# Two-layer trunk: gated convolution and pooling mixer, then biased attention

A Trainium2 kernel in raw Bass, and a series of changes to it. Each change is traced through the code, then its result is given.

The kernel streams 49 weight units through the four slots of `raw`. Units in `NATIVE` are multiplied in fp32 against `H`; every other unit is cut into `w_hi` by the scalar engine and `w_lo` by the vector engine, in a ring of three slots, and multiplied as three partial products. Units 0 and 1 run on `H` before the RMS division and their results are scaled later, while `over_rms` rewrites `H` in place for the units that follow. The vector engine threads convolution taps, window sums and gates between the cuts, and the second layer adds per-head attention. Counting semaphores such as `unit_done`, `hi_cut`, `lo_cut`, `h_ready` and `hlo_ready` order the engines.

## The inputs

The reference program's inputs, by name, type and shape:

~~~text
x: float32 [1, 256, 1024]
norm0_g: float32 [1, 1024]
w_in0: float32 [1, 1024, 5120]
pool_w: float32 [1, 4, 256, 256]
pool_scale: float32 [1, 1024]
conv_w: float32 [1, 31, 1024]
conv_b: float32 [1, 1024]
cnorm_g: float32 [1, 1024]
cnorm_b: float32 [1, 1024]
w_out0: float32 [1, 2048, 1024]
norm1_g: float32 [1, 1024]
w_in1: float32 [1, 1024, 4096]
q_norm_g: float32 [1, 64]
k_norm_g: float32 [1, 64]
w_out1: float32 [1, 1024, 1024]
~~~

## The kernel

This version passes the check below. Parts that the changes do not touch are left out, as marked.

~~~python
from contextlib import ExitStack
import concourse.bass as bass
from concourse import mybir
F32 = mybir.dt.float32
F32R = mybir.dt.float32r
ALU = mybir.AluOpType
ACT = mybir.ActivationFunctionType
AX_X = mybir.AxisListType.X
P = 128
S = 256
D = 1024
KD = D // P
TT = S // P
HEADS, DH = 16, 64
TAPS = 31
PAD = TAPS - 1
EPS = 1e-6
UNIT = 2048
UC = UNIT // KD
WINDOWS = (2, 4, 8, 16)
APAD = 16
FAR = 1.0e30
BG = [2 * i for i in range(4)]
BV = [2 * i + 1 for i in range(4)]
A = [8 + g for g in range(4)]
ZB = [12 + i for i in range(4)]
PW = 16
ZA = [17 + i for i in range(4)]
OA = [21 + i for i in range(4)]
OB = [25 + i for i in range(4)]
Z1 = [29 + i for i in range(4)]
KU = [33 + 3 * j for j in range(4)]
QU = [34 + 3 * j for j in range(4)]
VU = [35 + 3 * j for j in range(4)]
O1 = [45 + i for i in range(4)]
NU = 49
NATIVE = frozenset((3, 5, 7, 9, 11, 13, 15, 17, 19))
WARM = 20
RAW = 4
CUT = 3
G0, PS, CB, CG, CBETA, G1 = (8 * i for i in range(6))
GQ, GK = 48, 49
CW = 50
NV = CW + KD * TAPS
IC = 0
DIST = IC + 4 * 15
IDN = DIST + 384
QSC = IDN + P
NC = QSC + KD
def cut_index(n):
    return sum(1 for m in range(n) if m not in NATIVE)
CUTS = [n for n in range(NU) if n not in NATIVE]
STEPS = 24
CUT_HI_AT, CUT_LO_AT = 2, 5
SUM_AT, NORM_AT = 0, 4
KT_AT, QT_AT = 15, STEPS + 1
def head_steps(j):
    gap, to_turn, to_values, first = (6, 7, 10, 4) if j < 3 else (4, 6, 9, 3)
    scores = [gap * i + first for i in range(4)]
    return scores, [s + to_turn for s in scores], [s + to_values for s in scores]
TAPS_PER_SLOT = 11
CONV_GROUPS = ((0, 1), (2, 3), (4, 5, 6))
CONV_PE = 7
CONV_CUT = 16
CONV_ORDER = [(c, k) for group in CONV_GROUPS for k in range(TAPS) for c in group]
EARLY = (BG[0], BV[0]), (Z1[0], Z1[1])
def hybrid_trunk(nc, xT, w, vec, const, out):
    with ExitStack() as ctx:
        def sb(name, shape, dt=F32):
            return ctx.enter_context(nc.sbuf_tensor(name, shape, dt))
        def sem(name):
            return ctx.enter_context(nc.semaphore(name))
        raw = sb("raw", [P, RAW, UNIT])
        w_hi = sb("w_hi", [P, CUT, UNIT], F32R)
        w_lo = sb("w_lo", [P, CUT, UNIT], F32R)
        X = sb("X", [P, KD, S])
        H = sb("H", [P, KD, S])
# ... lines 78 to 80 left out
        ya_lo = sb("ya_lo", [P, KD, S], F32R)
        yb_hi = sb("yb_hi", [P, KD, S], F32R)
        yb_lo = sb("yb_lo", [P, KD, S], F32R)
        SQ = sb("SQ", [P, 2, 2 * S])
        root = sb("root", [P, S])
        rinv = sb("rinv", [P, S])
        V_ = sb("params", [P, NV])
        C_ = sb("consts", [P, NC])
# ... lines 89 to 96 left out
        def part(n):
            nonlocal at
            v = scratch[:, at:at + n]
            at += n
            return v
        U = part(KD * (PAD + S)).rearrange("p (c t) -> p c t", c=KD)
        V = part(KD * S).rearrange("p (c t) -> p c t", c=KD)
        SZ = part(2 * KD * S).rearrange("p (c t) -> p c t", c=2 * KD)
        YP = part(KD * S).rearrange("p (c t) -> p c t", c=KD)
        SG = part(2 * S)
        AP = part(2 * (APAD + S)).rearrange("p (c t) -> p c t", c=2)
        W1 = part(2 * (APAD + S)).rearrange("p (c t) -> p c t", c=2)
        W2 = part(2 * (APAD + S)).rearrange("p (c t) -> p c t", c=2)
        FX = part(2 * 15).rearrange("p (c t) -> p c t", c=2)
# ... lines 111 to 130 left out
        bank = [ctx.enter_context(nc.psum_tensor(f"bank{i}", [P, 512], F32)) for i in range(8)]
        TR, SC, PV = bank[4], (bank[5], bank[6]), bank[7]
# ... lines 133 to 162 left out
        def squares(group, m):
            if group == 1 and m >= 2:
                return (W1, W2)[m % 2].rearrange("p c t -> p (c t)")[:, 0:2 * S]
            return SQ[:, m % 2, :]
        def column(c, n=1):
            return V_[:, c:c + n]
        def halves(t, slot, half):
            return t[:, slot, half * (UNIT // 2):(half + 1) * (UNIT // 2)]
        @block.sync
        def _(sp):
            for i in range(2):
                sp.dma_start(X[:, 4 * i:4 * i + 4, :], xT[:, 4 * i:4 * i + 4, :]).then_inc(x_in[i], 16)
            for n in range(NU):
                m = n - RAW
                if m >= 0:
                    if m in NATIVE:
                        sp.wait_ge(unit_done, m + 1)
                    else:
                        sp.wait_ge(lo_cut, 2 * cut_index(m) + 2)
# ... lines 182 to 189 left out
        def _(pool):
# ... lines 191 to 208 left out
            for r in range(8):
                pool.wait_ge(qk_ss, r + 1)
                nc.gpsimd.tensor_scalar(sr[:, r % 2, :], ss[:, r % 2, :], EPS, None, ALU.add).then_inc(qk_sr, 1)
                pool.wait_ge(qk_sr, r + 1)
                nc.gpsimd.tensor_tensor(si[:, r % 2, :], sr[:, r % 2, :], mhalf[:, :], ALU.pow).then_inc(qk_si, 1)
        @block.scalar
        def _(act):
            def cut_hi(n):
                if n >= NU or n in NATIVE:
                    return
                s = cut_index(n)
                act.wait_ge(raw_in[n % RAW], 16 * (n // RAW + 1))
                if s >= CUT:
                    act.wait_ge(unit_done, CUTS[s - CUT] + 1)
                for half in range(2):
                    nc.scalar.copy(halves(w_hi, s % CUT, half), halves(raw, n % RAW, half)).then_inc(hi_cut, 1)
            def square(group, m, source):
                if m >= 2 and group != 1:
                    act.wait_ge(sq_used, 3 * group + m - 1)
                elif m < 2 and group >= 1:
                    act.wait_ge(rms_sum, group)
                nc.scalar.activation(squares(group, m), source[:, 2 * m:2 * m + 2, :], ACT.Square).then_inc(sq_ready, 1)
            def take_root(source, n):
                act.wait_ge(rms_sum, n)
                nc.scalar.activation(root[:, :], source[:, 0:S], ACT.Sqrt, bias=eps[:, 0:1]).then_inc(root_ready, 1)
            def high_h(step, m):
                act.wait_ge(h_ready, 4 * step + m + 1)
                to = h_hi if step % 2 else ya_hi
                nc.scalar.copy(to[:, 2 * m:2 * m + 2, :], H[:, 2 * m:2 * m + 2, :]).then_inc(hhi_ready, 1)
            def late_gate(layer, i, dst, func, done):
                act.wait_ge(late, 2 * layer + i + 1)
                nc.scalar.activation(dst, dst, func).then_inc(done, 1)
            act.dma_start(V_[:, :], vec).then_inc(vec_in, 16)
# ... lines 242 to 255 left out
            for n in range(1, OA[0] + 1):
                cut_hi(n + 2)
                if n - 1 in ZA:
                    i = n - 1 - ZA[0]
                    act.wait_ge(ya_ready, i + 1)
                    nc.scalar.copy(ya_hi[:, 2 * i:2 * i + 2, :], SZ[:, 2 * i:2 * i + 2, :]).then_inc(yahi_ready, 1)
                if n in ZB:
                    g = n - ZB[0]
                    act.wait_ge(pooled, g + 1)
                    nc.scalar.copy(yb_hi[:, 2 * g:2 * g + 2, :], YP[:, 2 * g:2 * g + 2, :]).then_inc(phi_ready, 1)
                if n in BG:
                    i = n // 2
                    act.wait_ge(unit_done, n + 1)
                    if i >= 1:
                        act.wait_ge(u_ready, i)
                    nc.scalar.activation(SG[:, :], bank[n % 4][:, :], ACT.Sigmoid).then_inc(sig_ready, 1)
                if n in A:
                    g = n - A[0]
                    act.wait_ge(unit_done, n + 1)
                    if g == 0:
                        act.wait_ge(pads_set, 3)
                    else:
                        act.wait_ge(pooled, g)
                    nc.scalar.copy(AP[:, :, APAD:APAD + S],
                                   bank[n % 4][:, :].rearrange("p (c t) -> p c t", c=2)).then_inc(a_ready, 1)
                if n in ZB or n in ZA:
                    i = n - ZB[0] if n in ZB else n - ZA[0]
                    c = (KD if n in ZB else 0) + 2 * i
                    act.wait_ge(unit_done, n + 1)
                    nc.scalar.activation(SZ[:, c:c + 2, :], bank[n % 4][:, :].rearrange("p (c t) -> p c t", c=2),
                                         ACT.Silu).then_inc(sz_ready, 1)
                if n == A[3]:
                    act.wait_ge(conv_done, 2)
                    nc.scalar.activation(V[:, CONV_PE, :], bank[5][:, 0:S], ACT.Identity,
                                         bias=column(CB + CONV_PE)).then_inc(conv_out, 1)
                if n == PW:
                    act.wait_ge(unit_done, n + 1)
                    act.wait_ge(plo_ready, 4)
                    for e in range(KD):
                        nc.scalar.mul(YP[:, e, :], bank[4 + e // 2][:, S * (e % 2):S * (e % 2) + S],
                                      column(PS + e)).then_inc(yp_ready, 1)
            cut_hi(OA[0] + 3)
            for m in range(4):
                act.wait_ge(centred, m + 1)
                square(1, m, V)
            cut_hi(OB[0])
            take_root(bank[1], 2)
            for m in range(5):
                for c in (2 * m, 2 * m + 1) if m < 4 else ():
                    act.wait_ge(normed, m + 1)
                    nc.scalar.activation(V[:, c, :], V[:, c, :], ACT.Silu, bias=column(CBETA + c),
                                         scale=column(CG + c)).then_inc(swished, 1)
                if m >= 1:
                    act.wait_ge(yb_ready, m)
                    nc.scalar.copy(yb_hi[:, 2 * m - 2:2 * m, :], SZ[:, KD + 2 * m - 2:KD + 2 * m, :]).then_inc(ybhi_ready, 1)
            for n in range(OB[1], Z1[1]):
                cut_hi(n)
            for m in range(4):
                act.wait_ge(x_updated, m + 1)
                square(2, m, X)
                high_h(2, m)
            cut_hi(Z1[1])
            cut_hi(Z1[2])
            take_root(bank[0], 3)
            for m in range(4):
                high_h(3, m)
            def head_exp(h):
                for t, (a, b) in enumerate(((0, 128), (128, 384))):
                    act.wait_ge(neg_ready, 2 * h + t + 1)
                    if h >= 2 and t == 0:
                        act.wait_ge(p_turned, h - 1)
                    nc.scalar.activation(prob[:, h % 2, a:b], neg[:, h % 2, a:b], ACT.Exp, scale=-1.0,
                                         bias=nmax[:, h % 2, t:t + 1],
                                         accum_out=den[:, h % 2, t:t + 1]).then_inc(exped, 1)
            def head_turn_out(h):
                act.wait_ge(p_turned, h + 1)
                if h >= 2:
                    act.wait_ge(pv_done, h - 1)
                nc.scalar.copy(pT[:, h % 2, :], TR[:, 0:384]).then_inc(p_out, 1)
            def heads_hi(pair):
                act.wait_ge(oz_ready, pair + 1)
                nc.scalar.copy(ya_hi[:, pair, :], oz[:, pair % 2, :]).then_inc(ozhi_ready, 1)
            def attention_step(j, s):
                for quad, at in ((j - 1, s + STEPS), (j, s)):
                    if not 0 <= quad < 4:
                        continue
                    scores, turns, values = head_steps(quad)
# ... lines 343 to 347 left out
                    for i in (1, 3):
                        if at == values[i] + 2:
                            heads_hi(2 * quad + i // 2)
            for i, n in enumerate(Z1):
                if i:
                    cut_hi(n + 2)
# ... lines 354 to 356 left out
                else:
                    act.wait_ge(unit_done, n + 1)
                    nc.scalar.activation(to, bank[n % 4][:, :].rearrange("p (c t) -> p c t", c=2),
                                         ACT.Silu).then_inc(sz1_ready, 1)
            def qk_squares(n, j, isq):
                r = 2 * j + isq
                act.wait_ge(unit_done, n + 1)
                if r >= 1:
                    act.wait_ge(qk_ss, r)
                nc.scalar.activation(sq1[:, :], bank[n % 4][:, :], ACT.Square, scale=DH ** -0.5).then_inc(qk_sq, 1)
            def qk_turn_out(j, isq):
                r = 2 * j + isq
                act.wait_ge(qk_turned, r + 1)
                if isq:
                    act.wait_ge(qs_set, 1)
                for c in range(2):
                    nc.scalar.mul((qT if isq else kT)[:, j % 2, c, :], TR[:, c * S:c * S + S],
                                  qscale[:, 2 * j + c:2 * j + c + 1] if isq else column(GK)).then_inc(qk_out, 1)
            for j in range(4):
                for u, n in enumerate((KU[j], QU[j], VU[j])):
# ... lines 377 to 387 left out
                    else:
                        act.wait_ge(unit_done, n + 1)
                        if j >= 2:
                            act.wait_ge(pv_done, 4 * (j - 1))
                        nc.scalar.copy(vv[:, j % 2, :, :], bank[n % 4][:, :].rearrange("p (t c) -> p t c", t=2)
                                       ).then_inc(v_out, 1)
            for s in range(STEPS + 12):
# ... lines 395 to 397 left out
                if s == 2:
                    cut_hi(O1[0] + 2)
                if s == 10:
                    cut_hi(O1[0] + 3)
        @block.vector
        def _(dve):
            def cut_lo(n):
                if n >= NU or n in NATIVE:
                    return
                s = cut_index(n)
                for half in range(2):
                    dve.wait_ge(hi_cut, 2 * s + half + 1)
                    nc.vector.tensor_tensor(halves(w_lo, s % CUT, half), halves(raw, n % RAW, half),
                                            halves(w_hi, s % CUT, half).bitcast(F32), ALU.subtract).then_inc(lo_cut, 1)
            def gained(layer, m):
                for c in (2 * m, 2 * m + 1):
                    last = nc.vector.tensor_scalar(H[:, c, :], X[:, c, :], column((G0, G1)[layer] + c), None, ALU.mult)
                last.then_inc(h_ready, 1)
            def low_h(step, m):
                dve.wait_ge(hhi_ready, 4 * step + m + 1)
                hi, lo = (h_hi, h_lo) if step % 2 else (ya_hi, ya_lo)
                nc.vector.tensor_tensor(lo[:, 2 * m:2 * m + 2, :], H[:, 2 * m:2 * m + 2, :],
                                        hi[:, 2 * m:2 * m + 2, :].bitcast(F32), ALU.subtract).then_inc(hlo_ready, 1)
            def take_inverse(n):
                dve.wait_ge(root_ready, n)
                nc.vector.reciprocal(rinv[:, :], root[:, :]).then_inc(rinv_ready, 1)
                dve.wait_ge(rinv_ready, n)
            def over_rms(layer):
                for m in range(5):
                    if m < 4:
                        nc.vector.tensor_tensor(H[:, 2 * m:2 * m + 2, :], H[:, 2 * m:2 * m + 2, :],
                                                rinv[:, :].unsqueeze(1).to_broadcast([P, 2, S]),
                                                ALU.mult).then_inc(h_ready, 1)
                    if m:
                        low_h(2 * layer + 1, m - 1)
            def scale_late(layer, i, dst):
                n = EARLY[layer][i]
                dve.wait_ge(unit_done, n + 1)
                nc.vector.tensor_tensor(dst, bank[n % 4][:, :].rearrange("p (c t) -> p c t", c=2),
                                        rinv[:, :].unsqueeze(1).to_broadcast([P, 2, S]), ALU.mult).then_inc(late, 1)
            SG2 = SG[:, :].rearrange("p (c t) -> p c t", c=2)
            dve.wait_ge(vec_in, 16)
            for m in range(5):
                if m < 4:
# ... lines 442 to 452 left out
            def window_sums(g):
# ... lines 454 to 467 left out
                F = width - 1
                inv = C_[:, IC + 15 * g:IC + 15 * g + F].unsqueeze(1).to_broadcast([P, 2, F])
                nc.vector.scalar_tensor_tensor(YP[:, 2 * g:2 * g + 2, F:S], src[:, :, APAD + F:APAD + S], 1.0 / width,
                                               AP[:, :, APAD + F:APAD + S], ALU.mult, ALU.subtract)
                if g == 0:
                    dve.wait_ge(const_in, 16)
                nc.vector.tensor_tensor(FX[:, :, 0:F], src[:, :, APAD:APAD + F], inv, ALU.mult).then_inc(win, 1)
                dve.wait_ge(win, count + g + 2)
                nc.vector.tensor_tensor(YP[:, 2 * g:2 * g + 2, 0:F], FX[:, :, 0:F], AP[:, :, APAD:APAD + F],
                                        ALU.subtract).then_inc(pooled, 1)
            done = 0
            def taps(count, ready):
                nonlocal done
                for _ in range(count):
                    if done == len(CONV_ORDER):
                        return
                    c, k = CONV_ORDER[done]
                    group = next(g for g in CONV_GROUPS if c in g)
                    if max(group) // 2 >= ready:
                        return
                    src = U[:, c, k:k + S]
                    wk = column(CW + TAPS * c + k)
                    if k == 0:
                        if c == group[0]:
                            dve.wait_ge(u_ready, max(group) // 2 + 1)
                        nc.vector.tensor_scalar(V[:, c, :], src, wk, column(CB + c), ALU.mult, ALU.add).then_inc(tap, 1)
                    else:
                        dve.wait_ge(tap, done - len(group) + 1)
                        nc.vector.scalar_tensor_tensor(V[:, c, :], src, wk, V[:, c, :],
                                                       ALU.mult, ALU.add).then_inc(tap, 1)
                    done += 1
            dve.wait_ge(pads_set, 3)
            for n in range(1, OA[0] + 1):
                cut_lo(n + 2)
                m = n - 1
                if m in BV:
                    i = m // 2
                    dve.wait_ge(sig_ready, i + 1)
                    dve.wait_ge(unit_done, m + 1)
                    value = bank[m % 4][:, :].rearrange("p (c t) -> p c t", c=2)
                    if m in EARLY[0]:
                        scale_late(0, 1, W1[:, :, 0:S])
                        dve.wait_ge(late, 2)
                        value = W1[:, :, 0:S]
                    nc.vector.tensor_tensor(U[:, 2 * i:2 * i + 2, PAD:PAD + S], value, SG2, ALU.mult).then_inc(u_ready, 1)
                if m in A:
                    window_sums(m - A[0])
                if n in ZB:
                    g = n - ZB[0]
                    dve.wait_ge(phi_ready, g + 1)
                    nc.vector.tensor_tensor(yb_lo[:, 2 * g:2 * g + 2, :], YP[:, 2 * g:2 * g + 2, :],
                                            yb_hi[:, 2 * g:2 * g + 2, :].bitcast(F32), ALU.subtract).then_inc(plo_ready, 1)
                if m in ZA:
                    i = m - ZA[0]
                    dve.wait_ge(sz_ready, 4 + i + 1)
                    dve.wait_ge(yp_ready, 2 * i + 2)
                    nc.vector.tensor_tensor(SZ[:, 2 * i:2 * i + 2, :], SZ[:, 2 * i:2 * i + 2, :],
                                            YP[:, 2 * i:2 * i + 2, :], ALU.mult).then_inc(ya_ready, 1)
                taps(TAPS_PER_SLOT, (m + 1) // 2)
                if m in ZA:
                    dve.wait_ge(yahi_ready, i + 1)
                    nc.vector.tensor_tensor(ya_lo[:, 2 * i:2 * i + 2, :], SZ[:, 2 * i:2 * i + 2, :],
                                            ya_hi[:, 2 * i:2 * i + 2, :].bitcast(F32), ALU.subtract).then_inc(yalo_ready, 1)
            cut_lo(OA[0] + 3)
            taps(len(CONV_ORDER), 4)
            dve.wait_ge(mean_sum, 1)
            for m in range(4):
                nc.vector.tensor_tensor(V[:, 2 * m:2 * m + 2, :], V[:, 2 * m:2 * m + 2, :],
                                        bank[0][:, 0:S].unsqueeze(1).to_broadcast([P, 2, S]),
                                        ALU.subtract).then_inc(centred, 1)
            cut_lo(OB[0])
            take_inverse(2)
            dve.wait_ge(sq_ready, 8)
            for m in range(4):
# ... lines 542 to 544 left out
            for m in range(5):
# ... lines 546 to 549 left out
                if m >= 1:
                    dve.wait_ge(ybhi_ready, m)
                    nc.vector.tensor_tensor(yb_lo[:, 2 * m - 2:2 * m, :], SZ[:, KD + 2 * m - 2:KD + 2 * m, :],
                                            yb_hi[:, 2 * m - 2:2 * m, :].bitcast(F32), ALU.subtract).then_inc(yblo_ready, 1)
            for n in range(OB[1], Z1[1]):
                cut_lo(n)
            def residual(m, layer):
                if m < 3:
                    dve.wait_ge(bank_closed, 3 * layer + m + 1)
                else:
                    dve.wait_ge(unit_done, (Z1[0], NU)[layer])
                nc.vector.tensor_tensor(X[:, 2 * m:2 * m + 2, :], X[:, 2 * m:2 * m + 2, :],
                                        bank[(4, 0)[layer] + m][:, :].rearrange("p (c t) -> p c t", c=2),
                                        ALU.add).then_inc(x_updated, 1)
# ... lines 564 to 574 left out
            def head_bias(h):
                slope = 2.0 ** (-8.0 * (h + 1) / HEADS)
                dve.wait_ge(scored, h + 1)
                if h >= 2:
                    dve.wait_ge(exped, 2 * h - 2)
                for t, (a, b) in enumerate(((0, 128), (128, 384))):
                    nc.vector.tensor_tensor_reduce(neg[:, h % 2, a:b], dist[:, a:b], SC[h % 2][:, a:b], slope, 3.0e38,
                                                   ALU.add, ALU.min,
                                                   nmax[:, h % 2, t:t + 1]).then_inc(neg_ready, 1)
            def head_scale(h):
                dve.wait_ge(exped, 2 * h + 2)
                nc.vector.reciprocal(rden[:, h % 2, :], den[:, h % 2, :]).then_inc(rden_ready, 1)
                dve.wait_ge(rden_ready, h + 1)
                for t, (a, b) in enumerate(((0, 128), (128, 384))):
                    nc.vector.tensor_scalar(prob[:, h % 2, a:b], prob[:, h % 2, a:b], rden[:, h % 2, t:t + 1], None,
                                            ALU.mult).then_inc(prob_ready, 1)
            def heads_gate(pair):
                dve.wait_ge(pv_done, 2 * pair + 2)
                if pair >= 2:
                    dve.wait_ge(ozlo_ready, pair - 1)
                    dve.wait_ge(ozhi_ready, pair - 1)
                if pair == 0:
                    dve.wait_ge(sz1_ready, 4)
                nc.vector.tensor_tensor(oz[:, pair % 2, :], PV[:, 0:S], SZ1[:, pair, :], ALU.mult).then_inc(oz_ready, 1)
            def heads_lo(pair):
                dve.wait_ge(ozhi_ready, pair + 1)
                nc.vector.tensor_tensor(ya_lo[:, pair, :], oz[:, pair % 2, :], ya_hi[:, pair, :].bitcast(F32),
                                        ALU.subtract).then_inc(ozlo_ready, 1)
# ... lines 603 to 622 left out
            def qk_sums(j, isq):
                r = 2 * j + isq
                dve.wait_ge(qk_sq, r + 1)
                nc.vector.tensor_reduce(ss[:, isq, :], sq1[:, :].rearrange("p (h d) -> p h d", d=DH),
                                        AX_X, ALU.add).then_inc(qk_ss, 1)
            def qk_norm(n, j, isq):
                r = 2 * j + isq
                src = bank[n % 4][:, :].rearrange("p (h d) -> p h d", d=DH)
                dve.wait_ge(qk_si, r + 1)
                if r >= 2:
                    dve.wait_ge(qk_turned, r - 1)
                nc.vector.tensor_tensor(qn[:, isq, :, :].rearrange("p t (h d) -> p (t h) d", d=DH), src,
                                        si[:, isq, :].unsqueeze(2).to_broadcast([P, 8, DH]),
                                        ALU.mult).then_inc(qk_normed, 1)
            for j in range(4):
                for u, n in enumerate((KU[j], QU[j], VU[j])):
                    for step in range(8):
                        attention_step(j - 1, 8 * u + step)
                        if step == SUM_AT and u > 0:
                            qk_sums(j, u - 1)
                        if step == NORM_AT and u > 0:
                            qk_norm(n - 1, j, u - 1)
                        if step == CUT_LO_AT:
# ... lines 646 to 655 left out
        def _(pe):
            def product(dst, stationary, moving, start, stop):
                (wh, wl), (ah, al) = stationary, moving
                nc.tensor.matmul(dst, wh, ah, start=start, stop=False, skip_group_check=True)
                nc.tensor.matmul(dst, wh, al, start=False, stop=False, skip_group_check=True)
                return nc.tensor.matmul(dst, wl, ah, start=False, stop=stop, skip_group_check=True)
            def arrived(n, half):
                if n in NATIVE:
                    if half == 0:
                        pe.wait_ge(raw_in[n % RAW], 16 * (n // RAW + 1))
                else:
                    pe.wait_ge(lo_cut, 2 * cut_index(n) + half + 1)
            def piece(n, a, b):
                s = cut_index(n) % CUT
                return raw[:, n % RAW, a:b], (w_hi[:, s, a:b], w_lo[:, s, a:b])
            def channel_step(n, k, h_wait=None):
                if k % 4 == 0:
                    arrived(n, k // 4)
                if h_wait is not None and k % 2 == 0:
                    pe.wait_ge(hlo_ready, 4 * h_wait + k // 2 + 1)
                hi, lo = (ya_hi, ya_lo) if n in EARLY[0] + EARLY[1] else (h_hi, h_lo)
                for c in range(2):
                    a = k * UC + c * P
                    wr, wp = piece(n, a, a + P)
                    dst = bank[n % 4][:, c * S:c * S + S]
                    start, stop = k == 0 and c == 0, k == KD - 1
                    if n in NATIVE:
                        last = nc.tensor.matmul(dst, wr, H[:, k, :], start=start, stop=stop, skip_group_check=True)
                    else:
                        last = product(dst, wp, (hi[:, k, :], lo[:, k, :]), start, stop)
                if k == KD - 1:
                    last.then_inc(unit_done, 1)
            def token_step(n, k):
                if k % 4 == 0:
                    arrived(n, k // 4)
                _, (wh, wl) = piece(n, k * UC, (k + 1) * UC)
                for t in range(TT):
                    ah, al = h_hi[:, k, t * P:t * P + P], h_lo[:, k, t * P:t * P + P]
                    last = product(bank[n % 4][:, t * UC:t * UC + UC], (ah, al), (wh, wl),
                                   k == 0 and t == 0, k == KD - 1)
                if k == KD - 1:
                    last.then_inc(unit_done, 1)
            def out_product(n, kt, m, y, tile, acc, start, stop):
                a = kt * D + m * P
                wr, wp = piece(n, a, a + P)
                y_hi, y_lo = y
                return product(bank[acc + m // 2][:, S * (m % 2):S * (m % 2) + S], wp,
                               (y_hi[:, tile, :], y_lo[:, tile, :]), start and m % 2 == 0, stop)
            pe.wait_ge(ones_set, 1)
            for _ in range(WARM):
                nc.tensor.matmul(bank[7][:, 0:P], ones[:, :], ones[:, :], start=True, stop=True, skip_group_check=True)
            def square_sums(group, m, dst):
                pe.wait_ge(sq_ready, 4 * group + m + 1)
                nc.tensor.matmul(dst[:, 0:S], ones[:, :], squares(group, m)[:, 0:S], start=(m == 0), stop=False,
                                 skip_group_check=True)
                nc.tensor.matmul(dst[:, 0:S], ones[:, :], squares(group, m)[:, S:2 * S], start=False, stop=(m == 3),
                                 skip_group_check=True).then_inc(rms_sum if m == 3 else sq_used, 1)
            def conv_taps(a, b):
                if a == 0:
                    pe.wait_ge(u_ready, CONV_PE // 2 + 1)
                pe.wait_ge(diag_ready, 1 if a == 0 else 2)
                for k in range(a, b):
                    last = nc.tensor.matmul(bank[5][:, 0:S], diag[:, k - a, :], U[:, CONV_PE, k:k + S],
                                            start=(k == 0), stop=(k == TAPS - 1), skip_group_check=True)
                last.then_inc(conv_done, 1)
            for n in range(PW):
                if n >= 4:
                    m = n - 4
                    if m in BG and m not in EARLY[0]:
                        pe.wait_ge(sig_ready, m // 2 + 1)
                    elif m in BG:
                        pe.wait_ge(late, 1)
                    elif m in BV:
                        pe.wait_ge(u_ready, m // 2 + 1)
                    elif m in A:
                        pe.wait_ge(a_ready, m - A[0] + 1)
                for k in range(KD):
                    channel_step(n, k, {0: 0, 2: 1}.get(n))
                    if n == 0 and k >= 4:
                        square_sums(0, k - 4, bank[4])
                if n in (A[0], A[2]):
                    conv_taps(*((0, CONV_CUT) if n == A[0] else (CONV_CUT, TAPS)))
            n = PW
            for g in range(4):
                if g % 2 == 0:
                    arrived(n, g // 2)
                pe.wait_ge(plo_ready, g + 1)
                if g == 0:
                    pe.wait_ge(root_ready, 1)
                    pe.wait_ge(conv_out, 1)
                for ct in range(2):
                    for e in range(2):
                        a = (2 * g + ct) * UC + e * P
                        wr, wp = piece(n, a, a + P)
                        last = product(bank[4 + g][:, e * S:e * S + S], wp,
                                       (yb_hi[:, 2 * g + ct, :], yb_lo[:, 2 * g + ct, :]), ct == 0 and e == 0, ct == 1)
            last.then_inc(unit_done, 1)
            for n in ZA:
                if n != ZA[3]:
                    pe.wait_ge(sz_ready, n - ZA[0] + 2)
                for k in range(KD):
                    channel_step(n, k)
            def channel_mean(tiles):
                for c in tiles:
                    if c == CONV_PE:
                        pe.wait_ge(conv_out, 1)
                    else:
                        group = next(g for g in CONV_GROUPS if c in g)
                        pe.wait_ge(tap, CONV_ORDER.index((group[-1], TAPS - 1)) + 1)
                    last = nc.tensor.matmul(bank[0][:, 0:S], ones[:, :], V[:, c, :], start=(c == CONV_PE), stop=(c == 6),
                                            skip_group_check=True)
                if tiles[-1] == 6:
                    last.then_inc(mean_sum, 1)
            pe.wait_ge(yp_ready, KD)
            for i, n in enumerate(OA):
                pe.wait_ge(yalo_ready, i + 1)
                for kt in range(2):
# ... lines 773 to 775 left out
                    if i == 2 and kt == 0:
                        for m in range(4):
                            square_sums(1, m, bank[1])
                last.then_inc(unit_done, 1)
                if i == 0:
                    pe.wait_ge(sz_ready, 8)
# ... lines 782 to 784 left out
            for i in range(2):
                n = OB[i]
                pe.wait_ge(yblo_ready, i + 1)
                for kt in range(2):
                    arrived(n, kt)
                    for m in range(KD):
                        last = out_product(n, kt, m, (yb_hi, yb_lo), 2 * i + kt, 4, False, False)
                last.then_inc(unit_done, 1)
            def closing(units, y, first_tile, acc, ready, sums=False):
                pe.wait_ge(ready[0], ready[1])
                for n in units:
                    arrived(n, 1)
                for m in range(KD):
                    for u, n in enumerate(units):
                        for kt in range(2):
                            last = out_product(n, kt, m, y, first_tile + 2 * u + kt, acc, False, u == len(units) - 1 and kt == 1)
                        if m == KD - 1 and u == 0 and len(units) == 2:
                            last.then_inc(unit_done, 1)
                    if m % 2 == 1 and m < KD - 1:
                        last.then_inc(bank_closed, 1)
                    if m in (4, 6) and sums:
                        square_sums(2, m // 2 - 2, bank[0])
                last.then_inc(unit_done, 1)
            closing(OB[2:], (yb_hi, yb_lo), 4, 4, (yblo_ready, 4), sums=True)
            for n in Z1:
# ... lines 810 to 815 left out
            def turn_qk(j, isq):
                pe.wait_ge(qk_normed, 2 * j + isq + 1)
                turn_bank_free()
                for c in range(2):
                    for t in range(TT):
                        last = nc.tensor.transpose(TR[:, c * S + t * P:c * S + t * P + P],
                                                   qn[:, isq, t, c * P:c * P + P], ident)
                last.then_inc(qk_turned, 1)
                turned.append(("qk", 4 * j + 2 * isq + 2))
            turned = []
            def turn_bank_free():
                if turned:
                    kind, count = turned[-1]
                    pe.wait_ge(qk_out if kind == "qk" else p_out, count)
            def head_scores(h):
                j, c, r = h // 4, (h // 2) % 2, DH * (h % 2)
                pe.wait_ge(qk_out, 4 * j + 4)
                if h >= 2:
                    pe.wait_ge(neg_ready, 2 * h - 2)
                nc.tensor.matmul(SC[h % 2][:, 0:P], qT[r:r + DH, j % 2, c, 0:P], kT[r:r + DH, j % 2, c, 0:P],
                                 start=True, stop=True, skip_group_check=True)
                nc.tensor.matmul(SC[h % 2][:, P:P + S], qT[r:r + DH, j % 2, c, P:S], kT[r:r + DH, j % 2, c, :],
                                 start=False, stop=True, skip_group_check=True).then_inc(scored, 1)
            def head_turn(h):
                pe.wait_ge(prob_ready, 2 * h + 2)
                turn_bank_free()
                for i, (a, b) in enumerate(((0, 0), (128, 128), (256, 256))):
                    last = nc.tensor.transpose(TR[:, a:a + P], prob[:, h % 2, b:b + P], ident)
                last.then_inc(p_turned, 1)
                turned.append(("p", h + 1))
            def head_values(h):
                j, r = h // 4, DH * (h % 2)
                pe.wait_ge(p_out, h + 1)
                pe.wait_ge(v_out, j + 1)
                if h % 2 == 0 and h >= 2:
                    pe.wait_ge(oz_ready, h // 2)
                a = DH * (h % 4)
                nc.tensor.matmul(PV[r:r + DH, 0:S], vv[:, j % 2, 0, a:a + DH], pT[:, h % 2, 0:S],
                                 start=True, stop=False, skip_group_check=True)
                nc.tensor.matmul(PV[r:r + DH, P:S], vv[:, j % 2, 1, a:a + DH], pT[:, h % 2, S:S + P],
                                 start=False, stop=True, skip_group_check=True).then_inc(pv_done, 1)
            def attention_step(j, s):
                for quad, at in ((j - 1, s + STEPS), (j, s)):
                    if not 0 <= quad < 4:
                        continue
                    scores, turns, values = head_steps(quad)
                    for i in range(4):
                        if at == scores[i]:
                            head_scores(4 * quad + i)
                        if at == turns[i]:
                            head_turn(4 * quad + i)
                        if at == values[i]:
                            head_values(4 * quad + i)
            pe.wait_ge(const_in, 16)
            for j in range(4):
                for u, n in enumerate((KU[j], QU[j], VU[j])):
                    m = n - 4
                    if m in Z1:
                        pe.wait_ge(sz1_ready, m - Z1[0] + 1)
                    elif m in VU:
                        pe.wait_ge(v_out, VU.index(m) + 1)
# ... lines 877 to 888 left out
            for i in range(3):
                n = O1[i]
                for kt in range(2):
                    pe.wait_ge(ozlo_ready, 2 * i + kt + 1)
                    arrived(n, kt)
                    for m in [2, 3, 4, 5, 6, 7, 0, 1]:
# ... lines 895 to 901 left out
                        last = out_product(n, kt, m, (ya_hi, ya_lo), 2 * i + kt, 0, i == 0 and kt == 0, False)
                last.then_inc(unit_done, 1)
            while s < STEPS + 12:
                attention_step(4, s % STEPS)
# ... lines 906 to 912 left out
            for m in range(KD):
                last = out_product(O1[3], 1, m, (ya_hi, ya_lo), 7, 0, False, True)
                if m % 2 == 1:
                    last.then_inc(bank_closed if m < KD - 1 else unit_done, 1)
def kernel(x, norm0_g, w_in0, pool_w, pool_scale, conv_w, conv_b, cnorm_g, cnorm_b, w_out0,
           norm1_g, w_in1, q_norm_g, k_norm_g, w_out1):
# ... lines 919 to 921 left out
    def tiles(v):
        return np.asarray(v).reshape(KD, P).T
    def columns(wt, c):
        return np.asarray(wt)[0][:, c:c + UC].reshape(KD, P, UC).transpose(1, 0, 2).reshape(P, UNIT)
    def rows(wt, i):
        return np.asarray(wt)[0][2 * P * i:2 * P * (i + 1)].reshape(2, P, D).transpose(1, 0, 2).reshape(P, UNIT)
# ... lines 928 to 957 left out
    args = [nc.dram_tensor(n, a.shape, F32, kind="ExternalInput").ap() for n, a in arrays.items()]
    out = nc.dram_tensor("out", (P, KD, S), F32, kind="ExternalOutput").ap()
# ... lines 960 to 963 left out
~~~

## The check

Each version is built for the chip and then run in the instruction-level simulator with its race detector on. The run must end, and the outputs must be finite and agree with the reference within bounds. A version can fail by a data race (a PSUM bank conflict among them), a semaphore race, a deadlock, NaN or inf, wrong values, a read of memory that it has not written, or a refusal by the build. The simulator fills memory that was never written with NaN and refuses most reads of bytes that still belong to an earlier tile.

## Change 1, to the kernel above

~~~diff
--- before.py
+++ after.py
@@ -34,7 +34,7 @@
 VU = [35 + 3 * j for j in range(4)]
 O1 = [45 + i for i in range(4)]
 NU = 49
-NATIVE = frozenset((3, 5, 7, 9, 11, 13, 15, 17, 19))
+NATIVE = frozenset((0, 3, 5, 7, 9, 11, 13, 15, 17, 19))
 WARM = 20
 RAW = 4
 CUT = 3
@@ -58,7 +58,8 @@
     gap, to_turn, to_values, first = (6, 7, 10, 4) if j < 3 else (4, 6, 9, 3)
     scores = [gap * i + first for i in range(4)]
     return scores, [s + to_turn for s in scores], [s + to_values for s in scores]
-TAPS_PER_SLOT = 11
+def taps_in_slot(n):
+    return 18 if n in (A[0] + 1, A[2] + 1) else 11
 CONV_GROUPS = ((0, 1), (2, 3), (4, 5, 6))
 CONV_PE = 7
 CONV_CUT = 16
@@ -423,6 +424,8 @@
                 nc.vector.reciprocal(rinv[:, :], root[:, :]).then_inc(rinv_ready, 1)
                 dve.wait_ge(rinv_ready, n)
             def over_rms(layer):
+                if layer == 0:
+                    dve.wait_ge(unit_done, BG[0] + 1)
                 for m in range(5):
                     if m < 4:
                         nc.vector.tensor_tensor(H[:, 2 * m:2 * m + 2, :], H[:, 2 * m:2 * m + 2, :],
@@ -496,6 +499,7 @@
                         nc.vector.scalar_tensor_tensor(V[:, c, :], src, wk, V[:, c, :],
                                                        ALU.mult, ALU.add).then_inc(tap, 1)
                     done += 1
+            assert BG[0] in NATIVE
             dve.wait_ge(pads_set, 3)
             for n in range(1, OA[0] + 1):
                 cut_lo(n + 2)
@@ -523,7 +527,7 @@
                     dve.wait_ge(yp_ready, 2 * i + 2)
                     nc.vector.tensor_tensor(SZ[:, 2 * i:2 * i + 2, :], SZ[:, 2 * i:2 * i + 2, :],
                                             YP[:, 2 * i:2 * i + 2, :], ALU.mult).then_inc(ya_ready, 1)
-                taps(TAPS_PER_SLOT, (m + 1) // 2)
+                taps(taps_in_slot(n), (m + 1) // 2)
                 if m in ZA:
                     dve.wait_ge(yahi_ready, i + 1)
                     nc.vector.tensor_tensor(ya_lo[:, 2 * i:2 * i + 2, :], SZ[:, 2 * i:2 * i + 2, :],
@@ -671,7 +675,10 @@
             def channel_step(n, k, h_wait=None):
                 if k % 4 == 0:
                     arrived(n, k // 4)
-                if h_wait is not None and k % 2 == 0:
+                if h_wait == 0 and n in NATIVE:
+                    if k % 2 == 0:
+                        pe.wait_ge(h_ready, k // 2 + 1)
+                elif h_wait is not None and k % 2 == 0:
                     pe.wait_ge(hlo_ready, 4 * h_wait + k // 2 + 1)
                 hi, lo = (ya_hi, ya_lo) if n in EARLY[0] + EARLY[1] else (h_hi, h_lo)
                 for c in range(2):
@@ -730,7 +737,7 @@
                     elif m in A:
                         pe.wait_ge(a_ready, m - A[0] + 1)
                 for k in range(KD):
-                    channel_step(n, k, {0: 0, 2: 1}.get(n))
+                    channel_step(n, k, {0: 0, 1: 0, 2: 1}.get(n))
                     if n == 0 and k >= 4:
                         square_sums(0, k - 4, bank[4])
                 if n in (A[0], A[2]):
~~~

The change moves unit 0 to the native path, which reads `raw` and `H`, gives unit 1 the `hlo_ready` wait, makes `over_rms(0)` wait on `unit_done`, and resizes two tap slots. Two things are to be checked: whether every unit 0 read of `H` falls between `gained` and the overwrite in `over_rms`, and whether unit 1 reads `ya_hi` and `ya_lo` only after they are written.

`gained(0, m)` writes tiles 2m and 2m+1 of `H`, and its second `tensor_scalar` increments `h_ready`. Unit 0 waits `pe.wait_ge(h_ready, k // 2 + 1)` at k = 0, 2, 4, 6, so counts 1 to 4 cover its eight tiles. Its matmul at k = 7 carries `unit_done`, and `over_rms(0)` opens with `dve.wait_ge(unit_done, BG[0] + 1)`, count 1. The Trainium skill (TensorE: Matmul & The Clock Gate) has matmuls complete in program order, so all reads of `H` end before the overwrite.

Unit 1 is outside `NATIVE`, so its `h_wait` of 0 reaches the `elif`, with counts 1 to 4 of `hlo_ready`. `high_h(0, m)` fills two tiles of `ya_hi`; `low_h(0, m)` waits `hhi_ready` m + 1, fills the same tiles of `ya_lo` and increments `hlo_ready`. Each count therefore covers both buffers.

Cut indices and `CUTS` shift together: unit 6 has index 3 and still awaits `unit_done` 2. Slots 2 to 21 offer 18 × 11 + 2 × 18 = 234 taps for 217 entries.

Verdict: it passes the check.

Result: the version passed the check.

## Change 2, to the kernel above

~~~diff
--- before.py
+++ after.py
@@ -284,6 +284,10 @@
                     act.wait_ge(unit_done, n + 1)
                     nc.scalar.activation(SZ[:, c:c + 2, :], bank[n % 4][:, :].rearrange("p (c t) -> p c t", c=2),
                                          ACT.Silu).then_inc(sz_ready, 1)
+                if n in ZB:
+                    g = n - ZB[0]
+                    act.wait_ge(pooled, g + 1)
+                    nc.scalar.copy(yb_hi[:, 2 * g:2 * g + 2, :], YP[:, 2 * g:2 * g + 2, :]).then_inc(phi_ready, 1)
                 if n == A[3]:
                     act.wait_ge(conv_done, 2)
                     nc.scalar.activation(V[:, CONV_PE, :], bank[5][:, 0:S], ACT.Identity,
@@ -300,6 +304,7 @@
                 square(1, m, V)
             cut_hi(OB[0])
             take_root(bank[1], 2)
+            cut_hi(OB[1])
             for m in range(5):
                 for c in (2 * m, 2 * m + 1) if m < 4 else ():
                     act.wait_ge(normed, m + 1)
@@ -308,15 +313,15 @@
                 if m >= 1:
                     act.wait_ge(yb_ready, m)
                     nc.scalar.copy(yb_hi[:, 2 * m - 2:2 * m, :], SZ[:, KD + 2 * m - 2:KD + 2 * m, :]).then_inc(ybhi_ready, 1)
-            for n in range(OB[1], Z1[1]):
+            for n in range(OB[2], Z1[1]):
                 cut_hi(n)
             for m in range(4):
                 act.wait_ge(x_updated, m + 1)
                 square(2, m, X)
                 high_h(2, m)
             cut_hi(Z1[1])
+            take_root(bank[0], 3)
             cut_hi(Z1[2])
-            take_root(bank[0], 3)
             for m in range(4):
                 high_h(3, m)
             def head_exp(h):
~~~

The change adds a copy of `YP` into `yb_hi` after the Silu of each `ZB` unit, and moves `cut_hi(OB[1])` and `take_root(bank[0], 3)` earlier. Two things are to be checked: whether each `phi_ready` count the vector engine awaits means its `yb_hi` tiles are final, and whether `cut_hi(OB[1])` waits on nothing that needs later scalar work.

At n = 12 the scalar loop holds a copy of `YP` into `yb_hi` tiles 0 and 1 before the Silu, and the added block writes the same tiles after it. Between them stand waits on `unit_done` 13 and `pooled` 1. `pooled` counts vector work. In the lines printed, `phi_ready` feeds only the vector subtract, whose `plo_ready` is first awaited in unit 16, so unit 12 does not depend on it. Neither wait proves the first copy complete, and the Trainium skill (ScalarE: Activation LUTs) says back-to-back ACTIVATEs overlap. The two writes of `yb_hi` race. Both store equal values, so this overlap alone would not harm a chip.

A second fault is real: `phi_ready` gains two per g, so the vector wait for 2 at g = 1 passes on g = 0's copies, before tiles 2 and 3 are written. It comes later, since count 2 needs the second copy.

`cut_hi(OB[1])` has index 17 and awaits `unit_done` 24, unit 23. That unit's printed waits, `yalo_ready` 3 and `sq_ready` 8, rest on earlier scalar work.

Verdict: it fails with a data race.

Result: the version failed with a data race.

~~~text
RaceCondition: Single-core race (core 0)
WRITE(yb_hi) without proper synchronization with prior op WRITE(yb_hi) which is Activation instruction #42, but this WRITE is only synchronized with Activation instructions through #37.
Prior Instruction I-293 : ACT TensorCopy wait:S[pooled]>=1 out=[dt.float32r@yb_hi_set:[[2048, 128], [1, 512]]] in=[dt.float32@scratch_set+8432:[[12800, 128], [1, 512]]]  update:S[phi_ready]++1
Current Instruction I-297 : ACT TensorCopy wait:S[pooled]>=1 out=[dt.float32r@yb_hi_set:[[2048, 128], [1, 512]]] in=[dt.float32@scratch_set+8432:[[12800, 128], [1, 512]]]  update:S[phi_ready]++1
~~~

## Change 3, on top of change 1

~~~diff
--- before.py
+++ after.py
@@ -675,10 +675,7 @@
             def channel_step(n, k, h_wait=None):
                 if k % 4 == 0:
                     arrived(n, k // 4)
-                if h_wait == 0 and n in NATIVE:
-                    if k % 2 == 0:
-                        pe.wait_ge(h_ready, k // 2 + 1)
-                elif h_wait is not None and k % 2 == 0:
+                if h_wait is not None and k % 2 == 0:
                     pe.wait_ge(hlo_ready, 4 * h_wait + k // 2 + 1)
                 hi, lo = (ya_hi, ya_lo) if n in EARLY[0] + EARLY[1] else (h_hi, h_lo)
                 for c in range(2):
@@ -737,7 +734,7 @@
                     elif m in A:
                         pe.wait_ge(a_ready, m - A[0] + 1)
                 for k in range(KD):
-                    channel_step(n, k, {0: 0, 1: 0, 2: 1}.get(n))
+                    channel_step(n, k, {0: 0, 2: 1}.get(n))
                     if n == 0 and k >= 4:
                         square_sums(0, k - 4, bank[4])
                 if n in (A[0], A[2]):
~~~

The change removes the `h_ready` branch from `channel_step`, so native unit 0 waits on `hlo_ready`, and drops the wait passed for unit 1. Two things are to be checked: whether unit 0's waits on `hlo_ready` cover all of `ya_hi` and `ya_lo` that unit 1 reads, and whether each `hlo_ready` count implies that the `H` tiles unit 0 reads are written.

Unit 0 keeps `h_wait` 0 and, with the branch gone, executes `pe.wait_ge(hlo_ready, 4 * h_wait + k // 2 + 1)` at k = 0, 2, 4, 6, for counts 1, 2, 3, 4. `low_h(0, m)` adds one count after `hhi_ready` m + 1, and so after `high_h(0, m)` wrote its two `ya_hi` tiles and after its own two `ya_lo` tiles. Count 4 means all eight tiles of both. Unit 1 follows unit 0 on the same tensor queue, behind that wait, and needs none of its own.

`high_h(0, m)` itself starts with `act.wait_ge(h_ready, 4 * step + m + 1)`, count m + 1, which `gained(0, m)` posts after writing `H` tiles 2m and 2m+1. The chain `h_ready`, `hhi_ready`, `hlo_ready` thus puts those writes before unit 0's reads.

No circle forms with `dve.wait_ge(unit_done, BG[0] + 1)`. Step 1 counts of `hlo_ready` start at 5 and are posted inside `over_rms(0)` after that wait, so the four step 0 calls stand ahead of it.

Verdict: it passes the check.

Result: the version passed the check.

## Change 4, on top of change 1

~~~diff
--- before.py
+++ after.py
@@ -58,8 +58,7 @@
     gap, to_turn, to_values, first = (6, 7, 10, 4) if j < 3 else (4, 6, 9, 3)
     scores = [gap * i + first for i in range(4)]
     return scores, [s + to_turn for s in scores], [s + to_values for s in scores]
-def taps_in_slot(n):
-    return 18 if n in (A[0] + 1, A[2] + 1) else 11
+TAPS_PER_SLOT = 11
 CONV_GROUPS = ((0, 1), (2, 3), (4, 5, 6))
 CONV_PE = 7
 CONV_CUT = 16
@@ -424,8 +423,6 @@
                 nc.vector.reciprocal(rinv[:, :], root[:, :]).then_inc(rinv_ready, 1)
                 dve.wait_ge(rinv_ready, n)
             def over_rms(layer):
-                if layer == 0:
-                    dve.wait_ge(unit_done, BG[0] + 1)
                 for m in range(5):
                     if m < 4:
                         nc.vector.tensor_tensor(H[:, 2 * m:2 * m + 2, :], H[:, 2 * m:2 * m + 2, :],
@@ -527,7 +524,7 @@
                     dve.wait_ge(yp_ready, 2 * i + 2)
                     nc.vector.tensor_tensor(SZ[:, 2 * i:2 * i + 2, :], SZ[:, 2 * i:2 * i + 2, :],
                                             YP[:, 2 * i:2 * i + 2, :], ALU.mult).then_inc(ya_ready, 1)
-                taps(taps_in_slot(n), (m + 1) // 2)
+                taps(TAPS_PER_SLOT, (m + 1) // 2)
                 if m in ZA:
                     dve.wait_ge(yahi_ready, i + 1)
                     nc.vector.tensor_tensor(ya_lo[:, 2 * i:2 * i + 2, :], SZ[:, 2 * i:2 * i + 2, :],
~~~

The change removes the `unit_done` wait at the head of `over_rms(0)` and returns every tap slot to `TAPS_PER_SLOT`, 11 taps. Two things are to be checked: whether the chain `rms_sum`, `root_ready`, `rinv_ready` orders all of unit 0's reads of `H` before `over_rms` overwrites it, and whether every entry of `CONV_ORDER` is still issued before `channel_mean` needs it.

Within unit 0 the tensor queue runs `channel_step(n, k, ...)` and then, for k >= 4, `square_sums(0, k - 4, bank[4])`. The step k = 7 holds the last read of `H`, and `square_sums(0, 3, ...)`, issued behind it, is the first to increment `rms_sum`. The Trainium skill (TensorE: Matmul & The Clock Gate) states that matmuls start and complete in program order, so `rms_sum` 1 means unit 0 has finished reading. `take_root` waits for it and posts `root_ready`; `take_inverse` waits for that, writes `rinv` and awaits `rinv_ready`. `over_rms(0)` multiplies by `rinv`, so its overwrite comes after every one of those reads without the removed wait.

`CONV_ORDER` has 7 × 31 = 217 entries. The slot at n = 1 has `ready` 0 and returns; slots 2 to 21 offer 20 × 11 = 220. Groups need `ready` 1, 2 and 4 and begin at n = 2, 7 and 13, where `ready` is 1, 3 and 6, so no slot is cut short before the end. `channel_mean` waits on `tap` 62, 124 and 217, all posted before the vector queue reaches `mean_sum`.

Verdict: it passes the check.

Result: the version passed the check.
